# A change to a kernel

A Trainium2 kernel in raw Bass. Each change is traced through the code before it is run; then its result is given, and at the end why.

## The inputs

From the reference program:

~~~python
D_MODEL = 1024
BATCH = 1
SEQ = 512
DEPTH = 1
GRID_W = 64
CTX_LEN = 256
M_HEADS = 8
M_QK_DIM = 64
M_V_DIM = 128
M_QK = M_HEADS * M_QK_DIM
M_V = M_HEADS * M_V_DIM
M_CHUNK = 64
H_HEADS = 8
H_K_DIM = 128
H_V_DIM = 128
H_K = H_HEADS * H_K_DIM
H_V = H_HEADS * H_V_DIM
H_CHUNK = 16
FFN_HIDDEN = 2816
N_MOD = 9
EPS = 1e-6
PROJ_SIZES = (M_QK, M_QK, M_V, M_V, 2 * M_HEADS, 2 * M_HEADS,
              H_K, 2 * H_K, H_V, H_V, D_MODEL, D_MODEL)
ATTN_HEADS = 8
KV_HEADS = 2
HEAD_DIM = 64
Q_PER_KV = ATTN_HEADS // KV_HEADS
ATTN_WIDTH = ATTN_HEADS * HEAD_DIM
KV_WIDTH = KV_HEADS * HEAD_DIM
SSM_WIDTH = D_MODEL - ATTN_WIDTH
SSM_GROUP = 16
SSM_GROUPS = SSM_WIDTH // SSM_GROUP
SSM_STATE = 64
CMP_BLOCK = 32
CMP_STRIDE = 16
CMP_HIDDEN = 256
SEL_BLOCK = 64
SEL_TOPN = 16
WINDOW = 512
Q_BLOCK = 128
FORCE_SCORE = 1.0e4
ROPE_THETA = 10000.0
FFN_DIM = 2816
CONV_WIDTH = 3
NORM_EPS = 1e-6
IN_WIDTH = ATTN_WIDTH + 6 * KV_WIDTH + 3 * ATTN_HEADS + SSM_WIDTH
def setup_inputs(seed=0):
    out = dict(first_inputs(seed))
    for name, value in second_inputs(seed + 1).items():
        if name != "x":
            out[name + "_2"] = value
    return out
def setup_inputs(seed=0):
    import zlib
    import numpy as np
    out = dict(_drawn_inputs(seed))
    spreads = {}
    factors = {'lam_re_2': 200.0,
     'lam_im_2': 32.24,
     'log_step_2': 38.008,
     'b_re_2': 36.68,
     'b_im_2': 38.072,
     'c_re_2': 37.624,
     'c_im_2': 37.152}
    for name, (base, spread) in spreads.items():
        noise = np.random.default_rng([zlib.crc32(name.encode()), seed]).standard_normal(out[name].shape)
        drawn = base * np.exp(spread * noise) if base else spread * noise
        out[name] = jnp.asarray(drawn.astype(out[name].dtype))
    for name, factor in factors.items():
        out[name] = (out[name] * factor).astype(out[name].dtype)
    return out
~~~

## The kernel

This version passes the check below. Parts that the changes do not touch are left out, as marked.

~~~python
import math
from contextlib import ExitStack
import numpy as np
import concourse.bass as bass
from concourse import mybir
F32 = mybir.dt.float32
FR = mybir.dt.float32r
U8 = mybir.dt.uint8
ALU = mybir.AluOpType
ACT = mybir.ActivationFunctionType
AX = mybir.AxisListType
D = 1024
KT = 8
TL = 512
# ... lines 15 to 25 left out
VEC = [
# ... lines 27 to 33 left out
    ("b_glu", 4), ("g_attn", 4), ("g_ssm", 4), ("conv_w", 132), ("conv_b", 44),
# ... lines 35 to 122 left out
def lay_out(a):
# ... lines 124 to 186 left out
    vec = {
# ... lines 188 to 201 left out
        "b_glu": cols(f["b_glu_2"][0]), "g_attn": cols(f["attn_norm_g_2"][0]),
# ... lines 203 to 212 left out
class Signal:
    def __init__(self, sem, by=1):
        self.sem, self.by, self.n, self.value = sem, by, 0, {}
    def of(self, *event):
        self.n += self.by
        if self.value.setdefault(event, self.n) != self.n:
            raise ValueError(f"{event} happens twice")
        return self.sem, self.by
    def at(self, *event):
        return self, self.value.get(event, 0)
# ... lines 223 to 230 left out
    def wait_ge(self, signal, value):
        if self.counting:
            return
        if value <= 0:
            raise ValueError(f"no such event of {signal.value}")
        if self.met.get(id(signal), 0) < value:
            self.met[id(signal)] = value
            self.e.wait_ge(signal.sem, value)
class Ring:
    def __init__(self, bufs):
        self.bufs, self.of = list(bufs), {}
# ... lines 242 to 248 left out
        self.of[key] = i
        return self.bufs[i]
    def give(self, key, *events):
        self.free.append((self.of[key], events))
# ... lines 253 to 271 left out
def build(nc, dr, out_dram, ctx):
    signals, rings = [], []
    def sig(name, by=1):
        signals.append(Signal(ctx.enter_context(nc.semaphore(name)), by))
        return signals[-1]
    def ring(bufs):
        rings.append(Ring(bufs))
        return rings[-1]
# ... lines 280 to 283 left out
    def al(name, n, dt=F32):
        c = nc.sbuf_tensor(f"{name}{count[0]}", [128, n], dt)
        count[0] += 1
        t = c.__enter__()
        held.append(c)
        return t[:, :]
# ... lines 290 to 292 left out
    def pair(name, nk, T):
        return tuple(al(name, nk * T, FR).rearrange("p (k t) -> p k t", k=nk) for _ in range(2))
    def halves_of():
        return ring([(al("wh", 2048, FR), al("wl", 2048, FR)) for _ in range(2)])
    def rows(ap, k):
        return ap.rearrange("p (k t) -> p k t", k=k)
    WRL = al("wl", SLOT * NSLOT, FR)
# ... lines 300 to 312 left out
    def vec(n):
        o, c = VOFF[n]
        return VECS[:, o:o + c]
# ... lines 316 to 326 left out
    a1l, a1c, aml, amc, a2l, b1a, b2a = [sm(8) for _ in range(7)]
    h1l, h1c, h2l = [sm(8) for _ in range(3)]
    s5c = {n: sm(32) for n in ("ls", "ph", "fr", "fi", "mag8", "ph8")}
    lb, olb, mx, e0, e1 = [sm(16).rearrange("p (d h) -> p d h", d=2) for _ in range(5)]
# ... lines 331 to 342 left out
    CB = [al("cb", 1024) for _ in range(2)]
# ... lines 344 to 348 left out
    Q1X = [al("q", TL) for _ in range(KT)]
    al("other", KT * TL)
    Q1C = [al("q", TC) for _ in range(KT)]
# ... lines 352 to 354 left out
    f1_tmp = [al("t", 512) for _ in range(3)]
# ... lines 356 to 360 left out
    def twice(name, n):
        r = al(name + "r", n, FR)
        back_to(len(held) - 1)
        return r, al(name, n)
    X1H, X1L = al("x1h", KT * TL, FR), None
    X1L, XMF = twice("x1l", KT * TL)
    x1h, x1l, xmf = rows(X1H, KT), rows(X1L, KT), rows(XMF, KT)
    after_x1 = len(held)
    C1H, C1L = al("c1h", KT * TC, FR), al("c1l", KT * TC, FR)
    c1h, c1l = rows(C1H, KT), rows(C1L, KT)
    after_c1 = len(held)
    VB = [al("v", 6 * 256).rearrange("p (i c) -> p i c", i=6) for _ in range(2)]
    after_v = len(held)
    HGW = [al("wh", 2048, FR) for _ in range(2)]
    after_hgw = len(held)
    SB = [al("s", 512) for _ in range(2)]
    after_s = len(held)
    HD = [{n: al("hd", w) for n, w in (("q", 512), ("gs", 512), ("b0", 768), ("b1", 768), ("k0", 768), ("k1", 768))}
          for _ in range(2)]
    DD = [{n: al("dd", w) for n, w in (("qi", 512), ("kn", 768), ("S", 512), ("dc", 4))} for _ in range(2)]
    AT = [al("at", 512) for _ in range(2)]
    OS = [al("os", 512) for _ in range(2)]
    back_to(after_s)
    al("other", 4096)
    XMS = al("xms", KT * TL)
    xms = rows(XMS, KT)
    back_to(after_s)
    qt = rows(al("qt", 4 * TL), 4)
    after_qt = len(held)
    mn = [None, None] + AT
    yc = [DD[0]["kn"][:, 256 * i:256 * i + 256] for i in range(3)]
    BR = XC[:, 0:1024]
    KS = XC[:, 1024:1792]
    EB = [X[:, 1024 * i:1024 * i + 1024] for i in range(4)]
    xsave, xmsave, hhsave = [nc.dram_tensor(n, (128, 4096), F32, kind="Internal").ap() for n in ("latents", "mixed", "hgrn")]
    HN = X
    hn = rows(HN, 4)
    kw = HN[:, 0:2048].rearrange("p (d i c) -> p d i c", d=2, i=2)
    kn = rows(HN[:, 2048:3072], 2)
    VM = al("vm", 6 * 1032)
    vm = VM.rearrange("p (i h c) -> p i h c", i=6, h=8)
    kt = rows(al("kt", 4 * TL), 4)
    Mr = al("mr", 512)
    gC, wC, uC, wcC = al("gc", 256), al("wc", 256), al("uc", 256), al("wcc", 128)
    gCv, wCv, uCv = [z.rearrange("p (i r) -> p i r", i=4) for z in (gC, wC, uC)]
    wcv = wcC.rearrange("p (i r) -> p i r", i=2)
    csl = al("cs", 2 * 4 * 129).rearrange("p (d j c) -> p d j c", d=2, j=4)
    A3 = al("a", 1280)
    back_to(after_hgw)
    WG = al("wg", 1024)
    wi, gu = WG[:, 0:512], WG[:, 512:1024]
    back_to(after_c1)
    GR4 = al("gr", 4 * 768)
    G, LFs, Bq, gr = [GR4[:, 768 * i:768 * i + 768] for i in range(4)]
    back_to(after_x1)
    NBS = al("nb", 2048)
    MGW = [al("wh", 2048, FR) for _ in range(2)]
    cols4 = sm(6)
    mxc, nmc, mC = cols4[0:64, 0:1], cols4[0:64, 1:2], cols4[0:64, 2:3]
    BR2, BK = XC[:, 0:1024], XC[:, 1024:1536]
    DN = [sm(2) for _ in range(2)]
    al("other", 1024)
    HHL, HHF = twice("hhl", 8 * TL)
    HHH = al("hhh", 8 * TL, FR)
    HML, HMF = twice("hml", 8 * TL)
    HMH = al("hmh", 8 * TL, FR)
    SV2 = al("sv", 2048)
    hhl, hhf, hhh, hml, hmf, hmh = [rows(z, 8) for z in (HHL, HHF, HHH, HML, HMF, HMH)]
    sv = [z[:, 512 * i:512 * i + 512] for z in (XC, SV2) for i in range(4)]
    ssq = sm(32)
    back_to(base)
    Q2 = [[al("q", TL) for _ in range(KT)] for _ in range(2)]
    back_to(base)
    al("other", 4 * 2048)
    Q3 = [al("q", TL) for _ in range(KT)]
    back_to(base)
    f2_x = pair("xs", KT, TL)
    f2_tmp = [al("t", 512) for _ in range(4)]
    f2_hid = pair("h", max(GR2), TL)
    f2_tmp += [al("t", 512) for _ in range(2)]
    f2_half = halves_of()
    S5C = al("s5c", NCST2 - NCSTA)
    POW = al("pow", 4 * 32 * (CH + 1)).rearrange("p (s g m) -> p s g m", s=4, g=32)
    SB5 = [al("sb5", 512).rearrange("p (m g c) -> p m g c", m=4, g=8) for _ in range(2)]
    B1, B2_, BM, BT = [al("bb", 128).rearrange("p (g c) -> p g c", g=8) for _ in range(4)]
    T5 = al("t5", 4736)
    A1 = al("a1", 1024)
    KO = A1[0:16, :]
    NIL = al("nil", 512)
    tab5 = nc.dram_tensor("s5_tables", (4, 128, 4736), F32, kind="Internal").ap()
    lag5 = nc.dram_tensor("s5_lags", (16, 32, 256), F32, kind="Internal").ap()
    uh5 = nc.dram_tensor("s5_u", (4, 128, 512), F32, kind="Internal").ap()
# ... lines 453 to 459 stand in the diff
    def cst2(n):
        o, c = COFF2[n]
        return C2[:, o:o + c]
    x2l = rows(al("x2l", KT * TL, FR), KT)
    back_to(len(held) - 1)
    mix = rows(al("mix", 8 * TL), 8)
    USR, US = twice("us", 4 * TL)
    us = rows(US, 4)
    q8 = rows(al("q8", 8 * TL), 8)
    K2R, K2 = twice("k2", 4 * TL)
    k2 = K2.rearrange("p (y h t) -> p y h t", y=2, h=2)
    vn = rows(al("vn", 4 * 280), 4)
    XK = al("xk", 2 * 2 * TL)
    xk = XK.rearrange("p (y h t) -> p y h t", y=2, h=2)
    RPR, RPF = twice("rp", 4 * TL)
    RP = [RPF[:, 512 * i:512 * i + 512] for i in range(4)]
    g1 = al("g1", 2 * 2 * 62).rearrange("p (y m c) -> p y m c", y=2, m=2)
    KC, VC = al("kc", 62), al("vc", 128)
    SCc = bn[0][:, 0:248]
    scv = SCc.rearrange("p (h n) -> p h n", h=8)
    PCT = [XM2[:, 1024:2048], XM2[:, 0:1024]]
    PB = RP
    rj = [al("rj", 1024)[:, 0:16 * 62].rearrange("p (j h n) -> p j h n", j=16, h=2) for _ in range(2)]
    back_to(len(held) - 2)
    PTR, PTA = twice("pt", 2048)
    PT = [z.rearrange("p (b h t) -> p b h t", b=8, h=2) for z in (PTA, XM2[:, 2048:4096])]
    c8 = sm(8)
    RC = [sm(8) for _ in range(2)]
    C2M = [sm(2) for _ in range(4)]
    SUM = [sm(8).rearrange("p (y h) -> p y h", y=2) for _ in range(2)]
    RS = [sm(8).rearrange("p (y h) -> p y h", y=2) for _ in range(2)]
    gv = vn[:, :, 256:280].rearrange("p i (h y) -> p i h y", y=3)
    ck2, cv2 = [vec(n).rearrange("p (k d) -> p k d", k=2) for n in ("ck2", "cv2")]
    pe = vec("pe").rearrange("p (y j) -> p y j", y=2)
    al("below", 1188)
# ... lines 495 to 507 stand in the diff
    back_to(base)
    f3_half = halves_of()
    f3_x = pair("xs", KT, TL)
    f3_tmp = [al("t", 512) for _ in range(6)]
    f3_hid = pair("h", max(GR2), TL)
    ZB = [al("z", 512) for _ in range(3)]
    UB = [al("u", 512) for _ in range(3)]
    back_to(base)
    fn = [al("t", 512) for _ in range(3)]
    XO = al("xo", KT * TL)
    xo = rows(XO, KT)
    back_to(0)
    banks = ring([p[:, :] for p in PS])
    slots = ring([WR[:, SLOT * i:SLOT * i + SLOT] for i in range(NSLOT)])
    landed = [sig(f"w{i}", 16) for i in range(NSLOT)]
    ld, xld, cld = sig("ld", 16), sig("xld", 16), sig("cld", 16)
    ldc, ldc2 = sig("ldc", 16), sig("ldc2", 16)
    setup = sig("setup")
    smallA = sig("small_act")
    m8P = sig("m8_pool")
    statA, statV, statP = sig("stat_act"), sig("stat_dve"), sig("stat_pe")
    rowP, rowA = sig("row_pe"), sig("row_act")
    mvV = sig("mv_dve")
    hiA, loV = sig("wsplit_hi"), sig("wsplit_lo")
    nuV, nhA, nlV = sig("norm_u"), sig("norm_hi"), sig("norm_lo")
    upP, dnP = sig("ffn_up"), sig("ffn_down")
    siluA, gateV, gateP = sig("ffn_silu"), sig("ffn_gate"), sig("ffn_gate_pool")
    hidA, hidP = sig("ffn_hid_hi"), sig("ffn_hid_lo")
    accV = sig("ffn_acc")
    convA, convV = sig("conv_act"), sig("conv_dve")
    cgV, cgA = sig("s5_const_dve"), sig("s5_const_act")
    def weight(key):
        i = slots.of.get((key,), 0)
        return slots.bufs[i][:, 0:key[2]], landed[i].at(key)
    def load(e, w, key, *done):
        ap = slots.take(w, key)
        e.dma_start(ap[:, 0:key[2]], dr[key[0]][key[1]][:, 0:key[2]]).then_inc(*landed[slots.of[(key,)]].of(key))
        slots.give((key,), *done)
    def sp_start(e, w):
        e.dma_start(VECS, dr["vec"]).then_inc(*ld.of("vec"))
        for u in range(2):
            load(e, w, ("ada", u, 2048), (rowP, u))
        o = COFF["rmF"][0]
        e.dma_start(CSTS[:, 0:o], dr["cst"][:, 0:o]).then_inc(*ldc.of("cst"))
        e.dma_start(X, dr["x"]).then_inc(*xld.of("x"))
        for u in range(2, 4):
            load(e, w, ("ada", u, 2048), (rowP, u))
        e.dma_start(XC, dr["ctx"]).then_inc(*cld.of("ctx"))
        for u in range(4, 8):
            load(e, w, ("ada", u, 2048), (rowP, u))
        e.dma_start(CSTS[:, o:NCST], dr["cst"][:, o:NCST]).then_inc(*ldc2.of("masks"))
        m = ("m8", 0, 896)
        ap = slots.take(w, m)
        e.dma_start(ap[:, 0:896], dr["m8"]).then_inc(*landed[slots.of[(m,)]].of(m))
        slots.give((m,), (m8P, "m8"))
    def pool_start(e, w):
        ap, there = weight(("m8", 0, 896))
        w.wait_ge(*there)
        e.tensor_copy(M8[:, :], ap).then_inc(*m8P.of("m8"))
    def logs(e):
        e.preload_act_table_set("natural_log_exp_and_others")
    def act_square(e, w, name, src, T, k, sq, gain=1.0):
        e.activation(sq[k], src[:, k, :], ACT.Square, scale=gain).then_inc(*statA.of(name, k))
    def dve_square(e, w, name, T, k, sq):
        if k:
            w.wait_ge(*statA.at(name, 0))
            w.wait_ge(*statA.at(name, k))
            if k >= 2:
                w.wait_ge(*statV.at(name, k - 1))
            e.tensor_tensor(sq[0], sq[0], sq[k], ALU.add).then_inc(*statV.of(name, k))
    def pe_squares(e, w, name, T, n_k, sq, free=None):
        b = banks.take(w, name)
        w.wait_ge(*statV.at(name, n_k - 2))
        mm(e, b[:, 0:T], ones128, sq[0], True, False)
        w.wait_ge(*statA.at(name, n_k - 1))
        mm(e, b[:, 0:T], ones128, sq[n_k - 1], False, True).then_inc(*statP.of(name))
        banks.give((name,), free or (statA, name, "ln"))
    def act_rsqrt(e, w, name, src, T, width, rs):
        e.activation(rs[:, 0:T], src[:, 0:T], ACT.Ln, scale=1.0 / width, bias=eps).then_inc(*statA.of(name, "ln"))
        w.wait_ge(*statA.at(name, "ln"))
# ... lines 588 to 597 left out
    def act_start(e, w):
# ... lines 599 to 611 left out
        logs(e)
# ... lines 613 to 636 left out
    def pe_start(e, w):
# ... lines 638 to 640 left out
        pe_squares(e, w, "x", TL, KT, Q1X)
        pe_rows(e, w, 2, 3)
        pe_squares(e, w, "c", TC, KT, Q1C)
# ... lines 644 to 779 left out
    def split_hi1(e, w, key, high):
        ap, there = weight(key)
        hi = high.take(w, key)
        w.wait_ge(*there)
        e.activation(hi[:, 0:key[2]], ap, ACT.Copy).then_inc(*hiA.of(key))
# ... lines 785 to 787 left out
    def split_lo1(e, w, key, high):
        ap, there = weight(key)
        w.wait_ge(*hiA.at(key))
        e.tensor_tensor(below(key), ap, high(key)[:, 0:key[2]].bitcast(F32), ALU.subtract).then_inc(*loV.of(key))
# ... lines 792 to 820 left out
    def act_norm3(e, w, parts, ybuf):
        for i, ((name, src, T, gain, shift, rs, hi, lo), k) in enumerate(norm_seq(parts)):
            w.wait_ge(*nuV.at(name, k))
            e.activation(hi[:, k, :], ybuf[i % 3][:, 0:T], ACT.Identity,
                         bias=shift[:, k:k + 1]).then_inc(*nhA.of(name, k))
    def ffn_calls(F):
        out, c = [], 0
        for kind, *_ in F.tiles:
# ... lines 829 to 840 left out
    def pe_then(e, w, F):
        for x, name, src, T, sq, gain, free in F.more["then"]:
            pe_squares(e, w, name, T, KT, sq, free)
# ... lines 844 to 864 left out
    def act_ffn(e, w, F):
        hh_, hl_ = F.hid
        for i, (kind, n, q, j, key) in enumerate(F.tiles):
            if 2 <= i + 1 < len(F.tiles):
                split_hi(e, w, F.tiles[i + 1][4], F.more["half"])
            if kind == "out" and n == len(F.groups) - 1:
                if q:
                    act_then(e, w, F, q - 1)
                else:
                    logs(e)
# ... lines 875 to 879 left out
            for x, (xh, xl, T) in enumerate(F.xs):
# ... lines 881 to 886 left out
                else:
                    cw, cb = F.more["conv"]
                    zb, ub = F.more["bufs"]
                    for y in range(2):
# ... lines 891 to 896 left out
                        e.activation(u, b, ACT.Identity, scale=cw[:, 2, f:f + 1],
                                     bias=cb[:, f:f + 1]).then_inc(*convA.of(j, y, "u"))
# ... lines 899 to 920 left out
        if F.more.get("mv"):
            for key in HGK[0:2]:
                split_hi1(e, w, key, hg_hi)
        act_then(e, w, F, 3)
    def dve_ffn(e, w, F):
# ... lines 926 to 933 left out
        for i, (kind, n, q, j, key) in enumerate(F.tiles):
# ... lines 935 to 961 left out
            else:
# ... lines 963 to 965 left out
                if F.more.get("mv") and n == len(F.groups) - 1 and q == 3:
                    for k2_ in HGK[0:2]:
                        split_lo1(e, w, k2_, hg_hi)
# ... lines 969 to 1057 left out
    sil1 = ring(f1_tmp)
# ... lines 1059 to 1091 left out
    hg_hi, mg_hi = ring(HGW), ring(MGW)
# ... lines 1093 to 1101 left out
    def act_mix(e, w):
# ... lines 1103 to 1106 left out
        for k in range(KT):
            src, dst = columns(xms, x1h, k)
            w.wait_ge(*nmV.at("mx", k))
            e.activation(dst, src, ACT.Identity, bias=m1(3)[:, k:k + 1]).then_inc(*pmA.of(k))
# ... lines 1111 to 1134 left out
    def hgrn_items():
        out = [("fill", 0, 0), ("split", value_key(0, 0))] + [("fill", 0, p) for p in (1, 3, 4, 6, 7, 8, 2, 5)]
        out += [("gates", 0), ("fill", 0, 9), ("split", ("whf", 1, 2048)), ("logs", 0)] + [("v", 0, i) for i in range(6)] + [("prep", 0, n) for n in range(LEAD)]
        for h in range(8):
            for i in range(14):
# ... lines 1140 to 1170 left out
                if i == 9 and h < 7:
                    out += [("gates", h + 1)] + fill
                    out += [("split", ("whf", h + 2, 2048))] if h < 6 else []
                    out.append(("logs", h + 1))
# ... lines 1175 to 1238 left out
    def pool_hgrn(e, w):
        w.wait_ge(*nlV.at("mc", KT - 1))
        w.wait_ge(*saveL.at("x"))
        for item, *a in HG:
# ... lines 1243 to 1258 left out
            elif item == "state" and a[2] == 0:
                h, j, _ = a
# ... lines 1261 to 1276 left out
    def act_hgrn(e, w):
        for item, *a in HG:
            if item == "fill":
# ... lines 1280 to 1289 left out
                bias = {"b0": vec("hb_f")[:, h:h + 1], "b1": vec("hb_f")[:, h + 8:h + 9], "q": vec("hb_q")[:, h:h + 1],
# ... lines 1291 to 1298 left out
                e.activation(z[dst][:, o:o + T], banks("fill", h, dst, which)[:, 0:T], ACT.Identity,
                             bias=bias).then_inc(*fA.of(h, dst, which))
                if p == 9:
                    w.wait_ge(*fA.at(h, "gs", "l"))
                    e.activation(SB[0], z["q"], ACT.Sigmoid).then_inc(*fA.of(h, "sq"))
                    e.activation(SB[1], z["gs"], ACT.Sigmoid).then_inc(*fA.of(h, "sg"))
                    logs(e)
            elif item == "logs":
                h, = a
                for j in range(2):
                    b = HD[h % 2][f"b{j}"]
                    e.activation(b, b, ACT.Ln, scale=olb[:, j, h:h + 1], bias=lb[:, j, h:h + 1]).then_inc(*fA.of(h, "ln", j))
            elif item == "gates":
# ... lines 1312 to 1318 left out
                for j in range(2):
                    e.activation(z[f"k{j}"], z[f"b{j}"], ACT.Sigmoid, scale=-1.0).then_inc(*fA.of(h, "k", j))
                    w.wait_ge(*fA.at(h, "k", j))
                    e.activation(z[f"b{j}"], z[f"b{j}"], ACT.Sigmoid).then_inc(*fA.of(h, "b", j))
                w.wait_ge(*fA.at(h, "b", 1))
            elif item == "split":
                split_hi1(e, w, a[0], hg_hi)
# ... lines 1326 to 1354 left out
            elif item == "out":
# ... lines 1356 to 1360 left out
                else:
                    w.wait_ge(*oP.at(h, "m"))
                    e.activation(SB[0], banks("m", h), ACT.Ln, scale=1.0 / 128, bias=eps).then_inc(*oA.of(h, "ln"))
                    w.wait_ge(*oA.at(h, "ln"))
                    e.activation(SB[0], SB[0], ACT.Exp, scale=-0.5).then_inc(*oA.of(h, "exp"))
    def dve_hgrn(e, w):
        for item, *a in HG:
# ... lines 1368 to 1375 left out
            elif item == "logs":
# ... lines 1377 to 1417 left out
            elif item == "split":
                split_lo1(e, w, a[0], hg_hi)
# ... lines 1420 to 1454 left out
                    e.tensor_copy(S[:, order[0], :], bu[:, 0:128]).then_inc(*stV.of(h, j, "S", 0))
# ... lines 1456 to 1462 left out
            elif item == "out" and a[1] == 1:
                h, _ = a
# ... lines 1465 to 1615 left out
    def act_mlstm(e, w):
        split_hi1(e, w, MLW[1], hg_hi)
# ... lines 1618 to 1622 left out
        e.activation(LFs, LFs, ACT.Ln, bias=1.0).then_inc(*gtA.of("ln"))
        logs(e)
        for j in range(2):
            R = slice(32 * j, 32 * j + 32)
            w.wait_ge(*gtV.at("neg", j))
            e.activation(gr[R, 512:768], gr[R, 512:768], ACT.Exp, bias=nmc[R]).then_inc(*gtA.of("wc", j))
            w.wait_ge(*gtV.at("M", j))
            e.activation(wi[R, :], Mr[R, :], ACT.Exp, scale=-1.0, bias=mC[R]).then_inc(*gtA.of("wi", j))
            w.wait_ge(*gtV.at("gu", j))
            e.activation(gu[R, :], gu[R, :], ACT.Exp, scale=-1.0).then_inc(*gtA.of("gu", j))
        for u in range(4):
            hg_hi.give((MLW[u],), (mlP, "v", u, 3))
            split_hi1(e, w, MLW[u + 2], hg_hi)
        for i in range(4):
            w.wait_ge(*mlP.at("k", i))
            e.activation(kt[:, i, :], banks("k", i), ACT.Identity, bias=vec("mb_k")[:, i:i + 1]).then_inc(*mlA.of("k", i))
        for u in range(2):
            hg_hi.give((MLW[4 + u],), (mlP, "kn", u, 1))
        split_hi1(e, w, MGK[0], mg_hi)
        w.wait_ge(*osL[0].at(6))
        w.wait_ge(*osL[1].at(7))
    def dve_mlstm(e, w):
        split_lo1(e, w, MLW[1], hg_hi)
# ... lines 1646 to 1682 left out
        for u in range(4):
# ... lines 1684 to 1689 left out
            split_lo1(e, w, MLW[u + 2], hg_hi)
# ... lines 1691 to 1801 left out
    def act_scan(e, w):
        w.wait_ge(*mlV.at("uC"))
        for item, n in ML:
            h, j = UNIT[n]
            col = 32 * j + h
            if item == "decay":
# ... lines 1808 to 1812 left out
                for i, (o, lo, hi) in enumerate(spans(n)):
                    p = o + 128 * i - lo
                    e.activation(a[:, p:p + 128], NM[:, 128 * i:128 * i + 128], ACT.Exp,
                                 bias=gCv[:, i, col:col + 1]).then_inc(*dcA.of(n, i, 0))
                    if hi - lo > 128:
                        r = (128 * i + 128, 512) if j == 0 else (0, 128 * i)
                        e.activation(a[:, o + r[0] - lo:o + r[1] - lo], NB[:, r[0]:r[1]], ACT.Exp,
                                     bias=gCv[:, i, col:col + 1]).then_inc(*dcA.of(n, i, 1))
# ... lines 1821 to 1841 left out
    def dve_scan(e, w):
        split_lo1(e, w, MGK[0], mg_hi)
# ... lines 1844 to 1890 left out
    def pe_scan(e, w):
        w.wait_ge(*mlV.at("C", 1, 3, 1))
        for item, n in ML[2:]:
# ... lines 1894 to 1904 left out
            elif item == "out":
                a, sp = AB[n % 3], spans(n)
                w.wait_ge(*wtV.at(n, 3))
                for hf in range(2):
                    b = banks.take(w, "i", n, hf)
                    for t in range(2):
                        T = 2 * hf + t
                        ss = list(range(0, T + 1) if j == 0 else range(T, 4))
                        for i in ss:
                            o, lo, hi = sp[i]
                            c = o - lo + 128 * T
                            m = mm(e, b[:, 129 * t:129 * t + 129], a[:, c:c + 128], vm[:, i, h, :], i == ss[0], i == ss[-1])
# ... lines 1917 to 1946 left out
    def act_merge(e, w):
        def begin(key):
            if mg_next(key):
                split_hi1(e, w, mg_next(key), mg_hi)
# ... lines 1951 to 1961 left out
        e.activation(ssq, ssq, ACT.Ln, scale=1.0 / 128, bias=eps).then_inc(*rnA.of("ln"))
        w.wait_ge(*rnA.at("ln"))
        e.activation(ssq, ssq, ACT.Exp, scale=-0.5).then_inc(*rnA.of("exp"))
        for u, key in enumerate(WO):
            if u:
                begin(key)
            for h in (2 * u, 2 * u + 1):
# ... lines 1969 to 1971 left out
                e.activation(SGB[h % 4], banks("wo", h), ACT.Sigmoid, bias=vec("mb_o")[:, h:h + 1]).then_inc(*mgA.of("o", h))
# ... lines 1973 to 1979 left out
        for m, key in enumerate(WG_):
            if m:
                begin(key)
            for j in range(2):
# ... lines 1984 to 1988 left out
                e.activation(SGB[(2 * m + j) % 4], banks("wgg", m, j), ACT.Sigmoid,
                             bias=vec(("mb_gm", "mb_gh")[j])[:, m:m + 1]).then_inc(*mgA.of("g", m, j))
# ... lines 1991 to 1995 left out
        logs(e)
# ... lines 1997 to 2009 left out
    def dve_merge(e, w):
# ... lines 2011 to 2019 left out
        split_lo1(e, w, WO[1], mg_hi)
# ... lines 2021 to 2030 left out
        for u, key in enumerate(WO):
            if u:
                split_lo1(e, w, mg_next(key), mg_hi)
# ... lines 2034 to 2037 left out
        split_lo1(e, w, mg_next(WG_[0]), mg_hi)
# ... lines 2039 to 2044 left out
        for m, key in enumerate(WG_):
            if m:
                split_lo1(e, w, mg_next(key), mg_hi)
            if mg_next(WP[m]):
                split_lo1(e, w, mg_next(WP[m]), mg_hi)
# ... lines 2050 to 2057 left out
        for u, key in enumerate(WM):
            if u < 3:
                split_lo1(e, w, mg_next(key), mg_hi)
# ... lines 2061 to 2076 left out
    def pe_merge(e, w):
        def branch(m_, y, wh, wl):
            name, xh, xl = (("hm", hmh, hml), ("hh", hhh, hhl))[y]
            b = banks.take(w, "wpp", m_, y)
# ... lines 2081 to 2083 left out
            m.then_inc(*mgP.of("p", m_, y))
            banks.give(("wpp", m_, y), (mgV, "s", m_, y))
# ... lines 2086 to 2105 left out
        for m_, key in enumerate(WG_):
            wh, wl = both_parts(w, key, mg_hi)
            for y in range(2):
                b = banks.take(w, "wgg", m_, y)
                for k in range(KT):
                    m = pe_group3(e, b, wh, wl, slice(128 * y, 128 * y + 128), x1h, x1l, k, k == 0, k == KT - 1)
                m.then_inc(*mgP.of("g", m_, y))
                banks.give(("wgg", m_, y), (mgA, "g", m_, y))
            wh, wl = both_parts(w, WP[m_], mg_hi)
            for y in (1, 0):
                branch(m_, y, wh, wl)
# ... lines 2117 to 2128 left out
        pe_squares(e, w, "n2", TL, KT, sv)
# ... lines 2130 to 2294 left out
    sil2 = ring(f2_tmp[0:3])
# ... lines 2296 to 2325 left out
    b2_parts = [("b2", xv, TL, b1a, m2(0), f2_tmp[5], x2h, x2l)]
# ... lines 2327 to 2350 left out
    def act_proj(e, w):
# ... lines 2352 to 2368 left out
        for y in range(2):
            for j in range(1, 16, 2):
                e.activation(rj[y][:, j, :, :], xk[:, y, :, 2 * j:2 * j + 481:16], ACT.Identity,
                             bias=pe[:, y, j:j + 1]).then_inc(*cpA.of("r", y, j))
# ... lines 2373 to 2447 left out
    def pe_b2(e, w):
# ... lines 2449 to 2452 left out
        def project(key, y, name, free, ready=False):
            wh, wl = parts(key)
            b = banks.take(w, "pr", *name)
            for k in range(KT):
                if ready:
                    w.wait_ge(*nlV.at("b2", k))
                m = pe_group3(e, b, wh, wl, slice(128 * y, 128 * y + 128), x2h, x2l, k, k == 0, k == KT - 1)
# ... lines 2460 to 2478 left out
        for y in range(2):
            two = [banks.take(w, "ch", y, m_) for m_ in range(2)]
            w.wait_ge(*cpV.at("r", y, 14))
            w.wait_ge(*cpA.at("r", y, 15))
            for i in range(2):
# ... lines 2484 to 2486 left out
                for m_ in range(2):
                    for j in range(8):
                        m = mm(e, two[m_][:, 0:62], wv[:, j, 128 * m_:128 * m_ + 128],
                               rj[y][:, 8 * i + j, :, :].rearrange("p h n -> p (h n)"), i + j == 0, i == 1 and j == 7)
                    m.then_inc(*cpP.of("h", y, i, m_))
            for m_ in range(2):
                banks.give(("ch", y, m_), (cpA, "g", y, m_))
        def values(half):
            wh, wl = parts(B2K[6 + half], 4)
            for i in range(4):
                b = banks.take(w, "vn", i) if half == 0 else banks("vn", i)
                t = slice(128 * i, 128 * i + 128)
                for k in range(4):
                    kk = 4 * half + k
                    mm(e, b[:, 0:280], x2h[:, kk, t], wh[:, k, :], kk == 0, False)
                    mm(e, b[:, 0:280], x2h[:, kk, t], wl[:, k, :], False, False)
# ... lines 2503 to 2566 left out
    def sp_att(e, w):
# ... lines 2568 to 2576 left out
        for jt in range(5):
            if jt < 4:
# ... lines 2579 to 2581 left out
                for t in range(CH):
                    e.dma_start(U8B[jt % 2][16 * t:16 * t + 16], chunks[t]).then_inc(*u8L[jt % 2].of(jt, t))
# ... lines 2584 to 2593 left out
                for t in range(CH):
                    e.dma_start(LAG[16 * t:16 * t + 16], lag5[:, 8 * jt:8 * jt + 8, 128 - 16 * t:256 - 16 * t]).then_inc(
# ... lines 2596 to 2605 left out
        for u in range(2):
            load(e, w, ("wglu", u, 1024), (glP, 2 * u + 1))
        for u in range(4):
            load(e, w, ("w2o", u, 2048), (glP, "o", 2 * u + 1))
    def act_att(e, w):
        logs(e)
# ... lines 2612 to 2614 left out
        for item, n, *more in B2:
# ... lines 2616 to 2627 left out
            elif item == "exps":
# ... lines 2629 to 2633 left out
                for y in range(2):
                    if n >= 2:
                        w.wait_ge(*tnP.at(n - 2, y))
                    e.activation(PB[(2 * n + y) % 4][:, 0:W], scores(n, y), ACT.Exp, scale=-1.0,
                                 bias=C2M[n % 4][:, y:y + 1],
# ... lines 2639 to 2656 left out
    def pool_att(e, w):
        WP, WQ, CA, c, s, mg = s5_table(T5B)
        for item, n, *more in B2:
            if item == "frame":
                w.wait_ge(*s5V.at(n, "f2"))
                e.tensor_tensor(W5, W5, TA, ALU.add).then_inc(*s5G.of(n, "w"))
# ... lines 2663 to 2674 left out
            elif item == "back":
# ... lines 2676 to 2680 left out
                e.tensor_tensor(XS5[:, :, 1:NC + 1], rows(W5, 8), rows(V5, 8), ALU.subtract).then_inc(*s5G.of(n, "x"))
    def dve_att(e, w):
# ... lines 2683 to 2687 left out
        for item, n, *more in B2:
# ... lines 2689 to 2745 left out
            elif item == "combine":
# ... lines 2747 to 2749 left out
                for o in range(2):
                    e.tensor_copy(mix[64 * o:64 * o + 64, 2 * kv:2 * kv + 2, 128 * i:128 * i + 128],
                                  b[:, :, o, :]).then_inc(*cbV.of(n, o))
            elif item == "frame":
# ... lines 2754 to 2760 left out
                tt(W5, bP, c, ALU.mult).then_inc(*s5V.of(n, "f1"))
# ... lines 2762 to 2764 left out
            elif item == "out5":
# ... lines 2766 to 2768 left out
                e.tensor_tensor_scan(W5, mg, W5, 0.0, ALU.mult, ALU.add).then_inc(*s5V.of(n, "scan_w"))
                w.wait_ge(*s5V.at(n, "scan_w"))
                tt(W5, W5, c, ALU.mult).then_inc(*s5V.of(n, "re"))
# ... lines 2772 to 2776 left out
    def pe_att(e, w):
# ... lines 2778 to 2780 left out
        for item, n, *more in B2:
# ... lines 2782 to 2786 left out
                        m = mm(e, b[:, 31 * h:31 * h + 31], q8[0:64, h, 128 * n:128 * n + 128],
                               KC[0:64, 31 * (h // 4):31 * (h // 4) + 31], True, True)
                    m.then_inc(*cmP.of(n, "s"))
                    banks.give(("cs", n), (cmV, n, "mask"))
                elif s == 2:
                    w.wait_ge(*cmV.at(n, "scaled"))
                    for v in range(2):
                        b = banks.take(w, "ct", n, v)
                        for h in range(4):
                            m = e.transpose(b[0:31, 128 * h:128 * h + 128], SCc[:, 31 * (4 * v + h):31 * (4 * v + h) + 31], ident)
                        m.then_inc(*cmP.of(n, "t", v))
                        banks.give(("ct", n, v), (cmA, n, "t", v))
            elif item == "scores":
                i, h, W = AU[n]
                for y in range(2):
                    if y == 0 or W > 256:
                        banks.take(w, "sc2", n, y)
                    mm(e, scores(n, y), q8[0:64, h, 128 * i:128 * i + 128], k2[0:64, y, h // 4, 0:W], True,
                       True).then_inc(*scP.of(n, y))
            elif item == "exps":
                for y in range(1 if AU[n][2] <= 256 else 2):
                    banks.give(("sc2", n, y), (exA, n, 1))
            elif item == "turned":
                i, h, W = AU[n]
                for y in range(2):
                    if y == 0 or W > 256:
                        banks.take(w, "tn", n, y)
                    p, t = PB[(2 * n + y) % 4], turned(n, y)
                    w.wait_ge(*wtG.at(n, y))
                    for c in range(0, W, 128):
                        m = e.transpose(t[:, c:c + 128], p[:, c:c + 128], ident)
                    m.then_inc(*tnP.of(n, y))
                for y in range(1 if W <= 256 else 2):
                    banks.give(("tn", n, y), (tnA, n, 1))
            elif item == "values":
                H = n // 2
                i, kv = H // 2, H % 2
                if n % 2 == 0:
                    banks.take(w, "val", H)
                c = slice(256 * (n % 2), 256 * (n % 2) + 256)
                o = banks("val", H)[0:64, c]
                w.wait_ge(*cmA.at(i, "t", kv))
                mm(e, o, VC[0:31, 64 * kv:64 * kv + 64], PCT[i % 2][0:31, 512 * kv + c.start:512 * kv + c.stop], True, False)
                w.wait_ge(*tnA.at(2 * n + 1, 1))
                w.wait_ge(*vnV.at(i, "cp"))
                for y in range(2):
                    for s in range(i + 1):
                        m = mm(e, o, vn[:, s, 128 * y + 64 * kv:128 * y + 64 * kv + 64],
                               blocks(2 * n)[:, (i + 1) * y + s, :, :].rearrange("p h t -> p (h t)"), False, y == 1 and s == i)
                m.then_inc(*vlP.of(n))
            elif item == "combine":
                banks.give(("val", n), (cbV, n, 1))
            elif item == "in":
                WP, WQ, CA, c, s, mg = s5_table(T5B)
                w.wait_ge(*inL.at(n))
                w.wait_ge(*u8L[n % 2].at(n, CH - 1))
                for name, wv in (("P", WP), ("Q", WQ)):
                    b = banks.take(w, name, n)
                    for g in range(8):
                        m = mm(e, b[:, NC * g:NC * g + NC], wv[:, g, :], U8B[n % 2][:, g, :], True, True)
                    m.then_inc(*s5P.of(n, name))
            elif item == "frame":
                banks.give(("P", n), (s5V, n, "f4"))
                banks.give(("Q", n), (s5V, n, "f3"))
            elif item == "sum":
                WP, WQ, CA, c, s, mg = s5_table(T5B)
                b = banks.take(w, "y", n)
                w.wait_ge(*ouL.at(n, CH - 1))
                w.wait_ge(*s5G.at(n, "x"))
                w.wait_ge(*s5V.at("zero"))
                for g in range(8):
                    o = b[:, NC * g:NC * g + NC]
                    mm(e, o, CA[:, g, 1:CH + 1, :].rearrange("p m c -> p (m c)"), XS5[:, g, 0:NC], True, False)
                    m = mm(e, o, LAG[:, g, :], U8B[n % 2][:, g, :], False, True)
                m.then_inc(*s5P.of(n, "Y"))
                banks.give(("y", n), (s5A, n, "Y"))
    glP, glA, glV = sig("glu_pe"), sig("glu_act"), sig("glu_dve")
    gnV, gnA, gnL = sig("ssm_norm"), sig("ssm_norm_hi"), sig("ssm_norm_lo")
    WO2 = [("w2o", u, 2048) for u in range(4)]
    endO = (glV, "x", 7)
# ... lines 2867 to 2872 stand in the diff
            e.activation(mixh[name][k], mix[:, k + (4 if name == "ss" else 0), :], ACT.Copy).then_inc(*gnA.of(name, k))
    def dve_mix_norm(e, w, name, src, gain, rs):
        w.wait_ge(*statA.at(name, "exp"))
        o = 4 if name == "ss" else 0
        for k in range(5):
            if k < 4:
                e.scalar_tensor_tensor(out=mix[:, o + k, :], in0=src[:, k, :], scalar=gain[:, k:k + 1], in1=rs, op0=ALU.mult,
                                       op1=ALU.mult).then_inc(*gnV.of(name, k))
            if k:
                w.wait_ge(*gnA.at(name, k - 1))
                e.tensor_tensor(mixl[name][k - 1], mix[:, o + k - 1, :], mixh[name][k - 1].bitcast(F32),
                                ALU.subtract).then_inc(*gnL.of(name, k - 1))
    def act_glu(e, w):
        for jt in range(4):
            w.wait_ge(*s5V.at(jt, "y"))
            e.activation(ys[:, jt, :], ys[:, jt, :], ACT.Gelu_apprx_tanh).then_inc(*glA.of("gelu", jt))
        w.wait_ge(*cbV.at(7, 1))
        for m in range(4):
# ... lines 2891 to 2914 stand in the diff
                split_hi(e, w, f3_first[1], f3_half)
    def dve_glu(e, w):
        for m in range(3):
# ... lines 2918 to 2938 stand in the diff
    def pe_glu(e, w):
        w.wait_ge(*glA.at("gelu", 3))
        for m_ in range(4):
            ap, there = weight(("wglu", m_ // 2, 1024))
            wv = rows(ap, 4)
            w.wait_ge(*there)
            b = banks.take(w, "glu", m_)
            c = 128 * (m_ % 2)
            for k in range(4):
# ... lines 2948 to 2954 stand in the diff
            b = banks("w2o", m_)
            for k in range(4):
                w.wait_ge(*gnL.at(norm, k))
                kk = k + (4 if norm == "ss" else 0)
                mm(e, b, wh[:, kk, c], mixh[norm][k], kk == 0, False)
                mm(e, b, wh[:, kk, c], mixl[norm][k], False, False)
                m = mm(e, b, wl[:, kk, c], mixh[norm][k], False, kk == KT - 1)
            if norm == "ss":
                m.then_inc(*glP.of("o", m_))
                banks.give(("w2o", m_), (glV, "x", m_))
# ... lines 2965 to 2971 stand in the diff
        for m_ in range(4, 8):
            banks.take(w, "w2o", m_)
            out(m_, "an")
            out(m_, "ss")
        pe_squares(e, w, "n3", TL, KT, SQS)
    nxV = sig("out_norm")
    out_ = sig("out", 16)
    cw = vec("conv_w").rearrange("p (y f) -> p y f", y=3)
    F3 = Ffn("f3", "f3i", "f3o", GR2, [(*f3_x, TL)], f3_hid, gate="conv", half=f3_half, conv=(cw, vec("conv_b")),
             bufs=(ring(ZB), ring(UB)), into=[(xv, m2(5))],
             norm=("n3",), then=[(0, "out", xv, TL, Q3, None, None)])
    f3_parts = [("n3", xv, TL, b2a, m2(3), f3_tmp[2], *f3_x)]
    end3 = (accV, "f3", len(GR2) - 1, 7, 0)
    def act_ffn3(e, w):
        w.wait_ge(*statP.at("n3"))
        act_rsqrt(e, w, "n3", banks("n3"), TL, D, f3_tmp[2])
        act_norm3(e, w, f3_parts, f3_tmp[3:6])
        act_ffn(e, w, F3)
        w.wait_ge(*statP.at("out"))
        act_rsqrt(e, w, "out", banks("out"), TL, D, f3_tmp[2])
    def dve_ffn3(e, w):
        w.wait_ge(*endO[0].at(*endO[1:]))
        split_lo(e, w, f3_first[1], f3_half)
        dve_norm3(e, w, f3_parts, f3_tmp[3:6])
        dve_ffn(e, w, F3)
        w.wait_ge(*end3[0].at(*end3[1:]))
        dve_norm(e, w, "out", xv, KT, vec("g_nf"), f3_tmp[2], xo, nxV)
    def pe_ffn3(e, w):
        pe_ffn(e, w, F3)
    def sp_out(e, w):
        for k in range(0, KT, 2):
            c = slice(TL * k, TL * (k + 2))
            w.wait_ge(*nxV.at("out", k + 1))
            e.dma_start(out_dram[:, c], XO[:, c]).then_inc(*out_.of(k))
        w.wait_ge(*out_.at(6))
    def sync_program(e, w):
        sp_start(e, w)
        sp_ffn(e, w, F1)
        sp_hgrn(e, w)
        sp_mlstm(e, w)
        sp_merge(e, w)
        sp_ffn(e, w, F2)
        sp_b2(e, w)
        sp_att(e, w)
        sp_ffn(e, w, F3)
        sp_out(e, w)
    def scalar_program(e, w):
        act_start(e, w)
        act_ffn1(e, w)
        act_mix(e, w)
        act_hgrn(e, w)
        act_mlstm(e, w)
        act_scan(e, w)
        act_merge(e, w)
        act_ffn2(e, w)
        act_b2(e, w)
        act_proj(e, w)
        act_att(e, w)
        act_glu(e, w)
        act_ffn3(e, w)
    def vector_program(e, w):
        dve_start(e, w)
        dve_ffn1(e, w)
        dve_mix(e, w)
        dve_hgrn(e, w)
        dve_mlstm(e, w)
        dve_scan(e, w)
        dve_merge(e, w)
        dve_ffn2(e, w)
        dve_b2(e, w)
        dve_proj(e, w)
        dve_att(e, w)
        dve_glu(e, w)
        dve_ffn3(e, w)
    def gpsimd_program(e, w):
        pool_start(e, w)
        pool_ffn(e, w, F1)
        pool_mix(e, w)
        pool_hgrn(e, w)
        pool_merge(e, w)
# ... lines 3052 to 3093 left out
~~~

## The check

Each version is built for the chip and then run in the instruction-level simulator with its race detector on. The run must end, and the outputs must be finite and agree with the reference within bounds. A version can fail by a data race, a semaphore race, a deadlock, NaN or inf, wrong values, a read of memory that it has not written, or a refusal by the build. The simulator fills memory that was never written with NaN and refuses most reads of bytes that still belong to an earlier tile. The race detector takes semaphore waits and drains, with what follows from them, as order. Queue order serves between TensorE's matmuls and transposes, except in the row-tile case below; on another engine it does not order a compute instruction's write after an earlier compute instruction's read, whatever the distance. It also counts as data races, when nothing orders them, two engines on one PSUM bank and 32-partition quadrant, reads included; two matmuls from different row tiles of one tiling mode into one bank and quadrant; and two Pool instructions in which different Q7 cores both read or both write the same 16 partitions, the cores being counted from each operand's start partition. A wait on an engine's compute instruction covers its earlier compute instructions. Most reads of SBUF or PSUM bytes last written under another tensor's name are refused, padding included.

## Change 1, to the kernel above

~~~diff
--- before.py
+++ after.py
@@ -453,7 +453,8 @@
     yh5 = nc.dram_tensor("s5_y", (4, 128, 512), F32, kind="Internal").ap()
     back_to(base)
     bn = [al("t", 512) for _ in range(3)]
-    x2h = rows(al("x2h", KT * TL, FR), KT)
+    X2HF = al("x2h", KT * TL, FR)
+    x2h = rows(X2HF, KT)
     back_to(len(held) - 1)
     XM2 = al("xm", KT * TL)
     C2 = al("c2", NCSTA)
@@ -495,13 +496,13 @@
     b2_half = halves_of()
     back_to(len(held) - 5)
     T5R, T5B = twice("cs", 4736)
-    LAG = rows(al("lag", 1024), 8)
-    U8B = [rows(al("u8", 512), 8) for _ in range(2)]
+    LUR, LU = twice("lu", 2048)
+    LAG, *U8B = [rows(LU[:, a:b], 8) for a, b in ((0, 1024), (1024, 1536), (1536, 2048))]
     W5, V5, TA, TB = [al("w5", 512) for _ in range(4)]
     XS5 = al("xs5", 8 * (NC + 1)).rearrange("p (g k) -> p g k", g=8)
     YT = TB
     ys = rows(XK, 4)
-    wo_hi = ring([T5R[:, 2048 * i:2048 * i + 2048] for i in range(2)])
+    wo_hi = ring([T5R[:, 0:2048], T5R[:, 2048:4096], LUR, X2HF[:, 0:2048]])
     mixh, mixl = [{n: [z[:, 512 * k:512 * k + 512] for k in range(4)] for n, z in (("an", a), ("ss", b))}
                   for a, b in ((USR, RPR), (K2R, PTR))]
     y2 = rows(XM2[:, 2048:4096], 4)
@@ -2867,6 +2868,10 @@
     SQS = [q8[:, k, :] for k in range(KT)]
     SQA = SQS[4:8]
     f3_first = [("f3i", j, 2048) for j in range(2)]
+    def act_gate(e, w, *tiles_):
+        for m in tiles_:
+            w.wait_ge(*glP.at(m))
+            e.activation(y2[:, m, :], banks("glu", m), ACT.Sigmoid, bias=vec("b_glu")[:, m:m + 1]).then_inc(*glA.of("sig", m))
     def act_mix_hi(e, w, name):
         for k in range(4):
             w.wait_ge(*gnV.at(name, k))
@@ -2891,24 +2896,23 @@
             act_square(e, w, "an", mix, TL, m, SQA)
         for key in WO2[0:2]:
             split_hi1(e, w, key, wo_hi)
-        for m in range(4):
-            w.wait_ge(*glP.at(m))
-            e.activation(y2[:, m, :], banks("glu", m), ACT.Sigmoid, bias=vec("b_glu")[:, m:m + 1]).then_inc(*glA.of("sig", m))
+        act_gate(e, w, 0, 1)
         logs(e)
         w.wait_ge(*statP.at("an"))
         act_rsqrt(e, w, "an", banks("an"), TL, 512, W5)
         act_mix_hi(e, w, "an")
+        act_gate(e, w, 2, 3)
+        logs(e)
         for m in range(4):
             w.wait_ge(*glV.at("y", m))
             act_square(e, w, "ss", y2, TL, m, SQS)
+        split_hi1(e, w, WO2[2], wo_hi)
         w.wait_ge(*statP.at("ss"))
         act_rsqrt(e, w, "ss", banks("ss"), TL, 512, V5)
         act_mix_hi(e, w, "ss")
+        split_hi1(e, w, WO2[3], wo_hi)
         split_hi(e, w, f3_first[0], f3_half)
         for m in range(8):
-            if m in (0, 2):
-                wo_hi.give((WO2[m // 2],), (glP, "o", m + 1))
-                split_hi1(e, w, WO2[2 + m // 2], wo_hi)
             w.wait_ge(*glV.at("x", m))
             act_square(e, w, "n3", xv, TL, m, SQS)
             if m == 5:
@@ -2918,21 +2922,21 @@
             dve_square(e, w, "an", TL, m, SQA)
         for key in WO2[0:2]:
             split_lo1(e, w, key, wo_hi)
+        dve_mix_norm(e, w, "an", mix, vec("g_attn"), W5)
         for m in range(4):
             w.wait_ge(*glA.at("sig", m))
             e.tensor_tensor(y2[:, m, :], y2[:, m, :], ys[:, m, :], ALU.mult).then_inc(*glV.of("y", m))
-        dve_mix_norm(e, w, "an", mix, vec("g_attn"), W5)
         for m in range(3):
             dve_square(e, w, "ss", TL, m, SQS)
+        split_lo1(e, w, WO2[2], wo_hi)
         dve_mix_norm(e, w, "ss", y2, vec("g_ssm"), V5)
+        split_lo1(e, w, WO2[3], wo_hi)
         split_lo(e, w, f3_first[0], f3_half)
         for m in range(8):
             if m >= 2:
                 dve_square(e, w, "n3", TL, m - 2, SQS)
             if m == 7:
                 dve_square(e, w, "n3", TL, 6, SQS)
-            if m in (2, 4):
-                split_lo1(e, w, WO2[m // 2 + 1], wo_hi)
             w.wait_ge(*glP.at("o", m))
             e.scalar_tensor_tensor(out=xv[:, m, :], in0=banks("w2o", m), scalar=m2(2)[:, m:m + 1], in1=xv[:, m, :],
                                    op0=ALU.mult, op1=ALU.add).then_inc(*glV.of("x", m))
@@ -2948,7 +2952,8 @@
                 m = mm(e, b, wv[:, k, c:c + 128], ys[:, k, :], k == 0, k == 3)
             m.then_inc(*glP.of(m_))
             banks.give(("glu", m_), (glA, "sig", m_))
-        pe_squares(e, w, "an", TL, 4, SQA)
+            if m_ == 1:
+                pe_squares(e, w, "an", TL, 4, SQA)
         def out(m_, norm):
             wh, wl = both_parts(w, WO2[m_ // 2], wo_hi)
             c = slice(128 * (m_ % 2), 128 * (m_ % 2) + 128)
@@ -2965,7 +2970,7 @@
         for m_ in range(4):
             banks.take(w, "w2o", m_)
             out(m_, "an")
-            if m_ == 0:
+            if m_ == 1:
                 pe_squares(e, w, "ss", TL, 4, SQS)
         for m_ in range(4):
             out(m_, "ss")
~~~

### Trace

**1. The hunks in order.**
- `X2HF` names the whole `x2h` tensor; the allocation is otherwise unchanged.
- `LAG` and the two `U8B` buffers become slices of one `LU`, with `LUR` a float32r tensor on the same bytes. `wo_hi` grows from two to four buffers: two in `T5R`, then `LUR`, then `X2HF[:, 0:2048]`.
- A new `act_gate` holds the sigmoid lines.
- ACT: gate tiles 0, 1 come before the "an" norm and 2, 3 after it. `WO2[2]` and `WO2[3]` are split before the n3 loop, and the `wo_hi.give` goes.
- DVE: `dve_mix_norm("an")` moves ahead of the `y` products, and `split_lo1` of `WO2[2]`, `WO2[3]` moves up.
- PE: "an" squares come after glu tile 1, and "ss" squares after `out(1, "an")`.

**2. Sizes of `LU`.** The old total is 1024 + 512 + 512 = 2048 floats, and `LU` is 2048. `rows(LU[:, 0:1024], 8)` gives 8 x 128, and each `U8B` gives 8 x 64. The DMA, matmul and slice shapes are as before, and nothing behind them moves.

**3. Does the split into `LUR` overtake readers of `LAG` or `U8B`?** The last printed reader is `mm(e, o, LAG[:, g, :], U8B[n % 2][:, g, :], False, True)` at n = 3, which increments `s5P.of(3, "Y")`. Bank "y" is given back on `(s5A, n, "Y")`, so ACT evacuates it. `act_glu` then begins with `w.wait_ge(*s5V.at(jt, "y"))` for jt = 0..3. The lines joining `s5A` to `s5V "y"` are left out, but the value is a product of that bank. On the printed lines the write to `LUR` is ordered. `WO2[2]` is written and read under the `LUR` name, so ownership holds too.

**4. Can the moved PE, ACT and DVE work deadlock?**
- PE: glu 0, glu 1, "an" squares, glu 2, glu 3, then the outs. "an" squares need `statA` an 3 and `statV` an 2, both before any gate.
- ACT: gates 0, 1 need `glP` 0, 1. `statP` "an" follows. `act_mix_hi("an")` needs `gnV` from DVE, which now runs this norm before the `y` products.
- ACT gates 2, 3 need glu 2, 3, which wait on nothing from this norm. DVE `y` 2 then gets its `sig` 2.
- ACT "ss" squares need `y`; PE "ss" squares need them in turn, after `out(0..1, "an")`, which needs `gnL` an 3.

No cycle appears.

**5. Do the early splits of `WO2[2]` and `WO2[3]` need weight slots that free late?** `NSLOT` is left out. The order of loads is wglu 0, 1, then w2o 0..3. With three slots, w2o 2 takes the slot freed by `glP` 3 and w2o 3 the slot freed by `glP ("o", 1)`. `out(1, "ss")` needs `gnL` "ss", which DVE finishes before `split_lo1(e, w, WO2[3], wo_hi)`. Two slots would already stall the old code: `f3i` 0 would wait for `("o", 5)`, behind the old later split of `WO2[2]`. So the slots add no cycle.

**6. PSUM banks.** "an", "ss" and the four early `w2o` tiles are taken from the ring with release events on their readers. With eight banks in turn: glu 0, 1 take B0, B1, "an" B2, glu 2, 3 B3, B4, w2o 0, 1 B5, B6, "ss" B7. Then w2o 2 reuses B0 after `sig` 0 and w2o 3 reuses B1 after `sig` 1. `Ring.take` is left out, but every give names the ACT or DVE read that empties the bank, so a reuse waits for it.

**7. Earlier users of `X2HF[:, 0:2048]`.** After `x2h`, `back_to(len(held) - 1)` pops it and `XM2` takes the same 4096 floats. Its first 2048 are `PCT`; the last 2048 are `y2`. PE reads `PCT` in "values", and ACT waited for `cbV.at(7, 1)`, the copy out of the last values bank. So the split does not overtake `PCT`, and it does not touch `y2`.

**8. Does anything later write those bytes before PE is finished?** Offsets in floats from `base`: `bn` is 3 x 512, so 0..1535. `x2h` and `XM2` are 1536..5631, and `X2HF[:, 0:2048]` is 1536..3583.

For the last stage the code says `back_to(base)` and `f3_half = halves_of()`. That is `[(al("wh", 2048, FR), al("wl", 2048, FR)) for _ in range(2)]`, so wh0 = 0..2047, wl0 = 2048..4095, wh1 = 4096..6143, wl1 = 6144..8191. `base` is not reassigned on any printed line between.

Therefore wh0 covers `X2HF[:, 0:512]`, and wl0 covers `X2HF[:, 512:2048]`. Before the change these bytes held only `bn`, dead `PCT` and a strip of `y2`. Now they hold the high part of `WO2[3]`.

**9. Order on that overlap.** ACT runs
`split_hi1(e, w, WO2[3], wo_hi)` and then at once `split_hi(e, w, f3_first[0], f3_half)`.
The first take of `wo_hi` goes to T5R low, the second to T5R high, the third to `LUR`, the fourth to `X2HF`. No wait on a reader of `X2HF` stands between the two ACT splits.

The readers are DVE's `split_lo1` (`high(key)[:, 0:key[2]].bitcast(F32)`) and PE's `out(6)`, `out(7)` through `both_parts(w, WO2[m_ // 2], wo_hi)`, since 6 // 2 = 3. The f3 write needs only `f3i` 0 landed. Its load may wait on a `w2o` slot, at best an early `glP ("o", ...)` event, which orders it after neither DVE's read of `X2HF` nor PE's. DVE then issues `split_lo(e, w, f3_first[0], f3_half)` into the low half, before the whole n3 loop and so before `glP ("o", 6)`.

**10. Could the body of `split_hi` (left out) wait for PE?** A wait there on `glP ("o", 7)` would hang: ACT's `act_square` of n3 comes after it, though `out(6)`, `out(7)` themselves do not need ACT. The bodies are unseen, but `f3_half` is a fresh ring whose first takes have no give, and the call passes no event of `glP`.

If the ring served the second pair first, wh1 and wl1 (4096..8191) would miss `X2HF`. Then `f3_first[1]` would reach wh0 at `m == 5`, after `glV` x 5 only, with `out(6)` and `out(7)` still unordered. Either order collides.

**11. Which symptom is met first.** ACT writes wh0 bytes unordered with DVE's read of `X2HF` and with PE's reads. The Trainium skill's architecture overview says the engines are independent and meet only through semaphores, so issue position gives no order between them. If the race did not stop the run, PE's reads in `out(6)` would find bytes last written under the name of the f3 "wh" tensor: a refused read, or wrong values.

**12. Weighing.** Steps 2 to 7 close. Step 9 is a fault on every schedule: the new `X2HF` buffer lies under `f3_half`, and no wait covering `out(6..7)` stands before the f3 split. The unordered write against DVE's and PE's reads ranks first, with the ownership refusal (G) second. The forecast is a data race.

Verdict before the run: it fails with a data race (chance of passing: 5 in 100).

### Result

The version failed with a data race.

~~~text
RaceCondition: Single-core race (core 0)
WRITE(wh192) without proper synchronization with prior op READ(x2h157) which is DVE instruction #2040, but this WRITE is only synchronized with DVE instructions through #2039.
Prior Instruction I-7455 : DVE TensorTensor wait:S[wsplit_hi]>=140 out=[dt.float32r@wl0_set+2048:[[8192, 128], [1, 2048]]] in=[dt.float32@w1_set+2048:[[8192, 128], [1, 2048]], dt.float32@x2h157_set:[[4096, 128], [1, 2048]]] op=AluOpType.subtract  update:S[wsplit_lo]++1
Current Instruction I-3091 : ACT Activation wait:S[w3]>=832 out=[dt.float32r@wh192_set:[[2048, 128], [1, 2048]]] in=[dt.float32@w1_set+6144:[[8192, 128], [1, 2048]], 0, 1, 0] func=ActivationFunctionType.Copy  update:S[wsplit_hi]++1
~~~

## Trying a fix

Step 9 found this: `wh192` is wh0 under `x2h157`; the ACT write is the `f3_first[0]` split, and DVE #2040 is `split_lo1` of `WO2[3]`, covered only through #2039. The fourth buffer needs bytes outside `f3_half` and dead by then: `XK`, whose `ys` ends with `glV` "y" 3.

~~~diff
--- before.py
+++ after.py
@@ -471,5 +471,5 @@
     k2 = K2.rearrange("p (y h t) -> p y h t", y=2, h=2)
     vn = rows(al("vn", 4 * 280), 4)
-    XK = al("xk", 2 * 2 * TL)
+    XKR, XK = twice("xk", 2 * 2 * TL)
     xk = XK.rearrange("p (y h t) -> p y h t", y=2, h=2)
     RPR, RPF = twice("rp", 4 * TL)
@@ -503,5 +503,5 @@
     YT = TB
     ys = rows(XK, 4)
-    wo_hi = ring([T5R[:, 0:2048], T5R[:, 2048:4096], LUR, X2HF[:, 0:2048]])
+    wo_hi = ring([T5R[:, 0:2048], T5R[:, 2048:4096], LUR, XKR])
     mixh, mixl = [{n: [z[:, 512 * k:512 * k + 512] for k in range(4)] for n, z in (("an", a), ("ss", b))}
                   for a, b in ((USR, RPR), (K2R, PTR))]
~~~

`XK` holds 2048 floats and starts above 19040 floats from `base`, past the 8192 of `f3_half`. ACT has waited for `glP` 3 and `glV` "y" 3, the last readers of `ys`, before it splits `WO2[3]`. Later f3 writes there follow the last `out`. `twice` keeps the space and the held count. The remaining risk is a left-out reader of `XK`, or a second fault hidden behind the first; both look small. Chance of passing: 88 in 100.

The patched version passed the check.

The run confirms that `XKR` removes the race, and the check met no second fault behind it; nothing was run on a chip. The patch cures the fault by choosing other bytes and adds no wait. It gives up nothing of the change: four buffers, early splits and moved gates stay. The name `X2HF` stays, but now only `x2h = rows(X2HF, KT)` uses it. That no left-out line reads `XK` late was a guess, which the pass supports.

## Why change 1 failed

The rule, from the message, is that a write must be ordered after an earlier read of its bytes. Before the change the f3 halves met only dead data there: ACT had waited for `cbV.at(7, 1)`, and no `wo_hi` buffer lay under them.

The Trainium skill's architecture overview calls unsynchronised access to one memory a real hazard, so the result on a chip could be wrong: the matmuls of `out(6)` and `out(7)` would likely read overwritten weights (not run).

The trace in hindsight. Steps 8 and 9 decided it, and the message bears them out. Step 10 is false at "A wait there on `glP ("o", 7)` would hang: ACT's `act_square` of n3 comes after it": `out(7)` precedes `pe_squares` of n3, and no printed wait of `out(6)` or `out(7)` is on an n3 square, so no hang is shown. Steps 3, 5, 6 and 10 leaned on left-out lines (`s5A`, `NSLOT`, `Ring.take`, `split_hi`). The message settles that f3's first split takes wh0. The second forecast, an ownership refusal at `X2HF`, was not reached in the run, and the patched version no longer gives those bytes to `wo_hi`. It keeps `LUR`, the moved gates and the early splits, and it met no deadlock.

To carry over. When a buffer is given a new use late in a stage, lay its float range over the next stage's allocations from the same base, and check that the first write there is ordered after the last reads of the buffer on every engine.
